# A change to a kernel

A Trainium2 kernel in raw Bass. Each change is traced through the code before it is run; then its result is given, and at the end why.

## The inputs

From the reference program:

~~~python
D_MODEL = 1024
BATCH = 1
SEQ = 256
DEPTH = 1
D_RNN = 1344
RNN_BLOCKS = 16
RNN_BLOCK_W = D_RNN // RNN_BLOCKS
RNN_CONV_W = 4
LRU_C = 8.0
N_HEADS = 16
N_KV = 4
HEAD_DIM = 64
GROUP = N_HEADS // N_KV
CMP_LEN = 32
CMP_STRIDE = 16
CMP_HIDDEN = 128
SEL_LEN = 64
N_SELECT = 16
WINDOW = 512
Q_BLOCK = 64
D_FF = 3 * D_MODEL
FFN_CONV_W = 3
EPS = 1e-6
NEG = -1e30
FORCE = 1e6
DEPTH_2 = 2
N_MIXERS = 4
N_HEADS_2 = D_MODEL // HEAD_DIM
ROPE_THETA = 10000.0
RMS_EPS = 1e-6
NEG_INF = -1e30
ATTN_QBLOCK = 128
MOBA_BLOCK = 256
MOBA_TOPK = 3
MOBA_QCHUNK = 32
MLA_HEADS = N_HEADS_2
MLA_Q_LORA = 3 * D_MODEL // 8
MLA_KV_LORA = D_MODEL // 4
MLA_NOPE = HEAD_DIM
MLA_ROPE = HEAD_DIM // 2
MLA_V = HEAD_DIM
DIL_GROUPS = ((128, 1), (512, 4), (2048, 16))
DIL_HEADS = N_HEADS_2
DIL_BLOCK = 128
SB_HEADS = N_HEADS_2
SB_QBLOCK = 128
D_FF_2 = ((8 * D_MODEL // 3 + 255) // 256) * 256
CONV_WIDTH = 3
_drawn_inputs = setup_inputs
def setup_inputs(seed=0):
    out = dict(first_inputs(seed))
    for name, value in second_inputs(seed + 1).items():
        if name != "x":
            out[name + "_2"] = value
    return out
def setup_inputs(seed=0):
    import zlib
    import numpy as np
    out = dict(_drawn_inputs(seed))
    spreads = {}
    factors = {'norm1_g': 5.21,
     'rg_b_a': 8.0,
     'rg_b_x': 8.0,
     'q_norm_g': 8.0,
     'k_cmp_norm_g': 8.0,
     'k_slc_norm_g': 8.0,
     'k_win_norm_g': 8.0,
     'cmp_pe_k': 8.0,
     'norm2_g': 3.007,
     'ffn_conv_b': 2.933,
     'norm_mix_2': 6.633,
     'norm_ffn_2': 3.029,
     'norm_final_2': 2.842,
     'b_q_norm_2': 8.0,
     'b_kv_norm_2': 8.0,
     'ffn_conv_b_2': 4.299}
    for name, (base, spread) in spreads.items():
        noise = np.random.default_rng([zlib.crc32(name.encode()), seed]).standard_normal(out[name].shape)
        drawn = base * np.exp(spread * noise) if base else spread * noise
        out[name] = jnp.asarray(drawn.astype(out[name].dtype))
    for name, factor in factors.items():
        out[name] = (out[name] * factor).astype(out[name].dtype)
    return out
~~~

## The kernel

This version passes the check below. Parts that the changes do not touch are left out, as marked.

~~~python
import collections
from contextlib import ExitStack
import numpy as np
import concourse.bass as bass
from concourse import mybir
F32 = mybir.dt.float32
F32R = mybir.dt.float32r
ALU = mybir.AluOpType
ACT = mybir.ActivationFunctionType
AX = mybir.AxisListType
P = 128
S = 256
TT = S // P
D = 1024
DT = D // P
D_RNN, RNN_BLOCKS = 1344, 16
BW = D_RNN // RNN_BLOCKS
RT = -(-D_RNN // P)
LRU_C = 8.0
NH, NKV, HD = 16, 4, 64
# ... lines 21 to 24 left out
QL, KVL, ROPE = 384, 256, 32
EPS = 1e-6
NEG = -1e30
RAW = 3
LATE = 3
RING = 6
WIN = 124
BODY = 6
# ... lines 33 to 35 left out
SLOTS = 4
def rnn_rows():
    out = np.zeros(D_RNN, np.int64)
# ... lines 39 to 46 left out
RNN_ROWS = rnn_rows()
def gate_blocks():
    out = []
    for m in range(RT):
        first = m - m % 2
        for gate in range(2):
            out += [(gate, m, k) for k in range(first, min(first + 2, RT))]
# ... lines 54 to 56 left out
STAGES = [("kvc", 4), ("rgate", RT), ("w1", 4), ("rx", RT), ("g", 1), ("lru", -(-len(GATES) // 8)), ("k", 4), ("q", 8),
          ("v", 4), ("yr", RT), ("mg", 16), ("ao", 8), ("wo", 8),
          ("ffn0", 3 * FFN_BLOCKS[0]),
          ("v1", 8), ("qk1", 16), ("wo1", 8), ("ffn1", 3 * FFN_BLOCKS[1]),
          ("c2", 6), ("uv", 2), ("ukq", 8), ("wo2", 8), ("ffn2", 3 * FFN_BLOCKS[2])]
BASE, N_CHUNKS = {}, 0
for _name, _n in STAGES:
    BASE[_name] = N_CHUNKS
    N_CHUNKS += _n
SIZE = dict(STAGES)
C2_ORDER = (3, 4, 5, 0, 1, 2)
QUERIES_AHEAD = 3
def latent_units():
    order = [("k", 0), ("k", 1)] + [("q", h) for h in range(QUERIES_AHEAD)]
    for i in range(NH):
        if i % 2 and i // 2 + 2 < DT:
            order.append(("k", i // 2 + 2))
        if i + QUERIES_AHEAD < NH:
            order.append(("q", i + QUERIES_AHEAD))
# ... lines 76 to 82 stand in the diff
         ("fcb1", FFN_BLOCKS[1]), ("fcw2", 3 * FFN_BLOCKS[2]), ("fcb2", FFN_BLOCKS[2]),
         ("ln2", 5)]
AT, N_SMALL = {}, 0
for _name, _n in SMALL:
    AT[_name] = (N_SMALL, _n)
    N_SMALL += _n
N_FIRST = AT["ident"][0]
TILE_STAGES = [("kvc", 4, "dve"), ("rgate", RT, "dve"), ("rx", RT, "dve"), ("lru", 2 * RT, "act"),
# ... lines 91 to 109 left out
def build(nc, weight_stream, small_in, x_in, out):
    with ExitStack() as ctx:
        def sb(name, shape, dt=F32):
            return ctx.enter_context(nc.sbuf_tensor(name, shape, dt))
        def sem(name):
            return ctx.enter_context(nc.semaphore(name))
        w_raw = sb("w_raw", [P, RAW, D])
# ... lines 117 to 127 left out
        arena = sb("arena", [P, 22904])
        bank = [ctx.enter_context(nc.psum_tensor(f"bank{i}", [P, 512], F32)) for i in range(8)]
        acc = bank[4:8]
        def par(name, a=0, n=None):
            at, size = AT[name]
            return small[:, at + a:at + (size if n is None else a + n)]
        def tiles(at, n, w=S):
            return arena[:, at:at + n * w].rearrange("p (k t) -> p k t", t=w)
        ident = par("ident")
        blk2 = par("blk2")
        ones = par("ones", 0, 1)
        eps_col = par("eps", 0, 1)
        eps64_col = par("eps", 1, 1)
        eps_sq_col = par("eps", 2, 1)
        squares = tiles(0, DT)
        x_norm = tiles(4096, DT)
        gelu_gate = tiles(0, RT)
        conv = tiles(2816, RT)
        r_gate = tiles(5632, RT)
        i_gate = tiles(8448, RT)
        decay = tiles(11264, RT)
        kv2 = tiles(2816, 8)
        windows = arena[:, 5632:5632 + CL // 2 * WIN]
        kv_scaled = tiles(8448, 4)
        rx_scaled = tiles(8448, 3)
# ... lines 153 to 156 left out
        q0 = tiles(14080, DT)
# ... lines 158 to 161 left out
        head_sq = tiles(22392, 2)
        y_rnn = tiles(0, DT)
        probs_t0 = tiles(2048, 4, 384)
        merge = tiles(4096, 16)
        cmp_p = arena[:, 8192:9216].rearrange("p (t h c) -> p t h c", t=TT, h=NH)
        probs0 = tiles(9216, 6, 384)
        cmp_s = arena[:, 11648:12128].rearrange("p (t h c) -> p t h c", t=TT, h=NH)
        cmp_pt = tiles(12288, 8, P)
        q1 = tiles(0, 8)
        k1 = arena[:, 2048:6144].rearrange("p (v k t) -> p v k t", v=2, k=8)
        v1 = arena[:, 6144:8192].rearrange("p (t c) -> p t c", t=TT)
        probs_t1 = tiles(8192, 4, 384)
        probs1 = tiles(9728, 6, 384)
# ... lines 175 to 180 stand in the diff
        probs_t2 = tiles(10240, 4, 384)
        probs2 = tiles(11776, 6, 384)
        c_raw = tiles(14336, 6)
        c_sq = tiles(15872, 5)
        c_norm = tiles(17152, 5)
        rope_a2 = tiles(18432, 2, 512)
        rope_b2 = tiles(19456, 2, 512)
        c64r = arena[:, 13824:14080]
        s64r = arena[:, 14080:14336]
        scaled_g = tiles(19456, 2)
        scaled_v = tiles(19968, 2)
        taps_g = tiles(20480, 2)
        taps_v = tiles(20992, 2)
        gelu_g = tiles(21504, 2)
        hidden = tiles(22016, 2)
# ... lines 196 to 213 left out
        chunk_loaded = [sem(f"chunk_loaded{i}") for i in range(RAW)]
# ... lines 215 to 226 left out
        acc_read = sem("accumulator_banks_read")
# ... lines 228 to 267 left out
        max_ready = sem("max_ready")
# ... lines 269 to 274 left out
        pv_done = sem("pv_done")
        cmp_scores = sem("cmp_scores")
        cmp_shifted = sem("cmp_shifted")
        cmp_probs = sem("cmp_probs")
        cmp_turned = sem("cmp_turned")
        cmp_copied = sem("cmp_copied")
        cmp_scaled = sem("cmp_probs_scaled")
        mg_scaled = sem("merge_gates_scaled")
# ... lines 283 to 289 stand in the diff
        c_std_ready = sem("latent_std_ready")
        c_rstd_ready = sem("latent_rstd_ready")
        c_spread = sem("latent_rstd_spread")
        c_normed = sem("latent_normed")
        k2_ready = sem("mla_rotated_keys_spread")
        keys_done = sem("mla_key_products")
        queries_done = sem("mla_query_products")
        keys_copied = sem("mla_keys_copied")
# ... lines 298 to 314 left out
        ACC_V, ACC_YR, ACC_WO, ACC_FFN0, ACC_V1, ACC_WO1, ACC_FFN1, ACC_V2, ACC_WO2, ACC_FFN2 = range(10)
# ... lines 316 to 327 left out
        MG_HALVES = 2 * (SIZE["mg"] - MG_EARLY)
        GATE_SPLITS = {0: 4, 1: 5, 2: 6, 3: 7, 4: 8, 5: 9, 7: 10, 9: 11, 11: 12, 13: 13, 15: 14, 17: 15}
        def latent_sums(which):
            return (bank[2] if which == 0 else acc[2])[:, 0:2]
        def latent_spread(which):
            return (bank[3] if which == 0 else acc[3])[:, 0:S]
        def query_bank(h):
            return bank[{0: 2, 2: 6}.get(h, 3)][:, 0:S]
        def key_bank(m):
            return bank[{0: 0, 1: 1}.get(m, 7)][:, 0:S]
# ... lines 338 to 341 left out
        def product_done(eng, kind, i):
            last = units_of(kind, i)[-1]
            if last % 8 == 7:
                eng.wait_ge(chunk_used, BASE["ukq"] + last // 8 + 1)
# ... lines 346 to 348 left out
        def latent_splits():
            out, at = collections.defaultdict(list), -1
            for q in range(-SIZE["uv"], SIZE["ukq"]):
                kind, i, _ = UNITS[max(8 * q + 7, 0)]
                at = max(at + 1, 2 * i - 3 if kind == "k" else i - QUERIES_AHEAD)
                out[at].append(BASE["ukq"] + q + RING)
            return out
# ... lines 356 to 362 stand in the diff
            def output(self, k):
                return self.outputs[k >= self.second and (k - self.second) % 2 == 0]
            def reused(self, k):
                return 1 if k > self.second else 0
        GATED_BANKS = Banks((0, 1, 2), (3, 4), (5,))
        LATER_BANKS = Banks((4, 5, 6), (0, 1), (2, 3), DT - 2)
        O_TILE = [[k for k in range(DT)], [k for k in range(DT)], [(5 + k) % RT for k in range(DT)]]
        def of(banks, i):
            return bank[banks[i % len(banks)]]
        def mg_bank(i):
            return bank[{0: 1, 2: 6, 3: 5}.get(i, 7 if i == 1 or i % 2 == 0 else 6)][:, 0:S]
# ... lines 374 to 380 left out
        def sum_banks(n):
            a, b = (bank[2], bank[3]) if n == 2 else (acc[0], acc[1])
# ... lines 383 to 387 left out
        def spread_bank(e):
            return bank[(0, 2, 3)[e % 3]]
# ... lines 390 to 394 left out
        def lru_posts(split, post):
            q = 0
            for t, (gate, m, _) in enumerate(LRU_GROUPS):
                post(t, gate, m)
                while q < SIZE["lru"] and (LRU_ENDS[t] >= 8 * q + 7 or t == len(LRU_GROUPS) - 1):
# ... lines 400 to 402 left out
        def _(sp):
            def load(c, turn=0, wait=True):
                if wait:
                    sp.wait_ge(low_ready, turn + c - RAW + 1)
                sp.dma_start(w_raw[:, c % RAW, :], weight_stream[turn + c]).then_inc(chunk_loaded[c % RAW], 16)
            for c in range(BODY):
                load(c, wait=c >= RAW)
# ... lines 410 to 417 stand in the diff
                load(c)
            for n, (k, size) in enumerate(LAST_PIECES[:-1]):
                sp.wait_ge(norm_ready, n + 1)
                sp.dma_start(out[:, k:k + size, :], x_norm[:, k:k + size, :]).then_inc(out_stored, 16)
            sp.wait_ge(out_stored, 16 * len(LAST_PIECES))
        @block.gpsimd
        def _(pool):
# ... lines 425 to 449 left out
            pool.wait_ge(rope_done, 17)
# ... lines 451 to 456 left out
        def _(pe):
            mm = nc.tensor.matmul
            def split_product(out_ap, c, col, high, low, start, stop):
                wh = w_high[:, c % RING, col:col + P]
                wl = w_low[:, c % RING, col:col + P]
                mm(out_ap, wh, high, start=start, stop=False, skip_group_check=True)
                mm(out_ap, wh, low, start=False, stop=False, skip_group_check=True)
                return mm(out_ap, wl, high, start=False, stop=stop, skip_group_check=True)
            def moving_product(out_ap, c, col, n, high, low, start, stop):
                wh = w_high[:, c % RING, col:col + n]
                wl = w_low[:, c % RING, col:col + n]
                mm(out_ap, high, wh, start=start, stop=False, skip_group_check=True)
                mm(out_ap, high, wl, start=False, stop=False, skip_group_check=True)
                return mm(out_ap, low, wh, start=False, stop=stop, skip_group_check=True)
            def chunk_here(c, turn=0):
                pe.wait_ge(low_ready, turn + c + 1)
            def tile_bank(t):
# ... lines 474 to 476 left out
                return bank[t % TILE_BANKS]
            def two_tiles(first, second, c, n):
                chunk_here(c + 1)
                for k in range(DT):
                    if k % 2 == 0:
                        pe.wait_ge(h_low_ready, H_N[n] + k // 2 + 1)
                    for out_ap, at in ((first, c), (second, c + 1)):
                        ins = split_product(out_ap, at, k * P, h_high[:, k, :], h_low[:, k, :], k == 0, k == DT - 1)
                        if k == DT - 1:
                            ins.then_inc(chunk_used, 1)
            def column_tiles(stage, high, low, h_wait=None, after=None, inside=None, norm=None, first=0):
# ... lines 488 to 491 left out
                for i in range(first if norm is None else 2, SIZE[stage]):
# ... lines 493 to 495 left out
                    for k in range(DT):
                        if i == 0 and h_wait:
                            h_wait(k)
                        last = split_product(b[:, 0:S], c, k * P, high[:, k, :], low[:, k, :],
# ... lines 500 to 502 left out
                    last.then_inc(chunk_used, 1)
                    if after:
                        after(i)
            def rows_of_bank(c, p, high, low, first, last):
                for m in (2 * p, 2 * p + 1):
                    ins = split_product(acc[p][:, (m % 2) * S:(m % 2 + 1) * S], c, m * P, high, low,
                                        first and m % 2 == 0, last)
                return ins
            def row_chunk(c, high, low, first=False, last=False):
                for p in range(4):
                    ins = rows_of_bank(c, p, high, low, first, last)
# ... lines 514 to 533 left out
            def norm_sums(n):
                if n:
                    pe.wait_ge(acc_read, 4 * ACC_OF_NORM[n] + 4)
# ... lines 537 to 546 left out
            def attention(n, items, q, k, v, probs, probs_t, use, ready, between, compressed=None, rows=True,
                          values_first=False):
                done, base, per_output = NH * n, NH // 2 * n, 2 if compressed else 1
                def scores(j):
# ... lines 551 to 555 left out
                    for i, t in (products[m] for m in order):
# ... lines 557 to 559 left out
                        at = slice(P * t, P * (2 * t + 1))
# ... lines 561 to 574 left out
                def values(j):
                    output, first = j // per_output, j % per_output == 0
# ... lines 577 to 579 left out
                    if first and compressed:
                        compressed(output, o)
                        first = False
# ... lines 583 to 622 left out
            def feed_forward(n, acc_use):
                base, s0, blocks = BASE[f"ffn{n}"], FFN_STEP0[n], FFN_BLOCKS[n]
                def gate_and_up(j, c, turn=0, more=0):
# ... lines 626 to 631 left out
                    for which, bank_read in enumerate((g_scaled, v_scaled)):
# ... lines 633 to 635 left out
                        for k in range(DT):
                            last = split_product(bank[2 * which + j % 2][:, 0:S], c + which, k * P,
                                                 h_high[:, k, :], h_low[:, k, :], k == 0, k == DT - 1)
                        last.then_inc(chunk_used, 1)
# ... lines 640 to 652 left out
                turns = (blocks - 3) // SLOTS
# ... lines 654 to 660 left out
                pe.wait_ge(hid_low, s0 + last)
                chunk_here(before)
                for pair in ((0, 1, 2), (3,)):
# ... lines 664 to 667 left out
                    if 0 in pair:
                        pe.wait_ge(hid_low, s0 + last + 1)
# ... lines 670 to 711 left out
            for t, (gate, m, blocks) in enumerate(LRU_GROUPS):
# ... lines 713 to 724 left out
                if t == 7:
                    pe.wait_ge(cmp_sq_ready, 1)
                    mm(acc[3][0:60, 0:1], cmp_ksq, blk2[:, 0:1], start=True, stop=True).then_inc(cmp_sumsq_ready, 1)
            def head_sums(e):
                pe.wait_ge(head_sq_ready, e + 1)
                if e == 0:
                    pe.wait_ge(acc_read, 4 * ACC_V + 2)
                for t in range(TT):
                    at = (t * 12 + e) * 2
# ... lines 734 to 748 left out
            def spread_roots(e):
                if e == 0:
                    pe.wait_ge(cmp_rstd_ready, 1)
                    mm(bank[0][:, 0:60], cmp_rstd[0:60, :].to_broadcast([60, P]), ident[0:60, 0:60],
# ... lines 753 to 758 left out
                for t in range(TT):
                    for j in range(2):
                        ins = mm(spread_bank(e)[HD * j:HD * (j + 1), t * P:(t + 1) * P],
# ... lines 762 to 765 left out
            for k in range(RT):
# ... lines 767 to 769 left out
                for p in (0, 3, 1, 2):
                    if k == 0 and p in (1, 2):
                        pe.wait_ge(acc_read, 4 * ACC_V + 2 + p)
# ... lines 773 to 776 left out
            def compressed_scores(t, e):
                dst = bank[0][:, (t * NH + 2 * e) * 16:(t * NH + 2 * e + 2) * 16]
                return mm(dst.rearrange("p (h c) -> p h c", h=2)[:, :, 0:NC], q0[:, e, t * P:(t + 1) * P],
# ... lines 780 to 798 left out
            for i in (1, 2):
                pe.wait_ge(acc_read, 4 * ACC_YR + i)
                merge_gates(i)
            pe.wait_ge(head_normed, 1 + 12)
            pe.wait_ge(acc_read, 4 * ACC_YR + 4)
            for i in (3, 4, 5, 6):
                merge_gates(i)
            def turn_compressed():
                pe.wait_ge(cmp_scaled, 1)
                for i in range(8):
                    ins = nc.tensor.transpose(bank[3 + i // 4][:, (i % 4) * P:(i % 4 + 1) * P],
# ... lines 810 to 822 left out
            def compressed_values(output, o):
                at = output % 2 * P
                for t in range(TT):
                    mm(o[:, t * P:(t + 1) * P], cmp_v[:, output // 2, at:at + P], cmp_pt[:, 4 * t + output // 2, :],
# ... lines 827 to 837 left out
            column_tiles("ao", r_high, r_low, first=3)
# ... lines 839 to 845 left out
            def values_all(stage, n_k, high, low, before=None, after=None, bank_read=None, inside=None):
                for k in range(n_k):
# ... lines 848 to 851 left out
                    for t in range(TT):
                        for half in range(2):
                            if k == 0 and bank_read is not None:
                                pe.wait_ge(acc_read, 4 * bank_read + 2 * t + half + 1)
                            ins = moving_product(acc[2 * t + half][:, :], c, half * 512, 512,
                                                 high[:, k, t * P:(t + 1) * P], low[:, k, t * P:(t + 1) * P],
                                                 k == 0, k == n_k - 1)
                        if t == TT - 1:
                            ins.then_inc(chunk_used, 1)
                        if inside:
                            inside(k, t)
                    if after:
                        after(k)
# ... lines 865 to 893 stand in the diff
                def free(p):
                    if p == 3:
                        if n == 2:
                            pe.wait_ge(rope_done, turned_keys)
                        else:
                            pe.wait_ge(keys_copied, turned_keys)
                    else:
# ... lines 901 to 904 left out
            def projection_parts(stage, j, part, high, low, h_wait, bank_free):
                for p, k in TAIL_PARTS.get((j, part), ()):
                    c = BASE[stage] + k
                    chunk_here(c)
                    h_wait(k)
                    if k == 0:
                        bank_free(p)
# ... lines 912 to 922 stand in the diff
            feed_forward(1, ACC_FFN1)
            def latent_norm_sums(which):
                first, last = ((0, 2), (3, 4))[which]
                pe.wait_ge(c_sq_ready, 2 - which)
                for t in range(TT):
                    for e in range(first, last + 1):
                        ins = mm(latent_sums(which)[:, t:t + 1], c_sq[:, e, t * P:(t + 1) * P], ones,
                                 start=e == first, stop=e == last)
                ins.then_inc(c_sumsq, 1)
            def latent_root_spread(which):
                pe.wait_ge(c_rstd_ready, 2 - which)
                for t in range(TT):
                    ins = mm(latent_spread(which)[:, t * P:(t + 1) * P],
# ... lines 936 to 966 left out
            def key_product(m):
                if m == 2:
                    pe.wait_ge(acc_read, 4 * ACC_V2 + 4)
# ... lines 970 to 974 left out
            def query_product(h):
                if h == 0:
                    pe.wait_ge(latent_low, 5)
                if h == 2:
                    pe.wait_ge(acc_read, 4 * ACC_V2 + 1)
                if h > 2:
                    pe.wait_ge(q2_copied, h)
                    pe.wait_ge(rope_done, 17 + h)
# ... lines 983 to 985 left out
            def queries_and_keys(h):
# ... lines 987 to 990 left out
                pe.wait_ge(rope_done, 17 + h + 1)
# ... lines 992 to 1001 left out
            def queries_keys_and_bank(h):
                queries_and_keys(h)
                if h < 2:
                    pe.wait_ge(acc_read, 4 * ACC_V2 + 2 + h)
# ... lines 1006 to 1016 left out
            for n, (k, size) in enumerate(LAST_PIECES):
                pe.wait_ge(x_squared, 4 * 6 + n + 1)
                for m in range(k, k + size):
                    for t in range(TT):
                        ins = mm(bank[2][:, t:t + 1], squares[:, m, t * P:(t + 1) * P], ones,
# ... lines 1022 to 1024 left out
            for t in range(TT):
                ins = mm(bank[3][:, t * P:(t + 1) * P], rstd_col[:, t:t + 1].to_broadcast([P, P]), ident,
# ... lines 1027 to 1029 left out
        def _(act):
            fn = nc.scalar.activation
            def split_high(c, i=None, steps=2):
                if c >= N_CHUNKS:
                    return
                turn, turn_dma = (0, 0) if i is None else (3 * steps * i, 16 * (3 * steps // RAW) * i)
                act.wait_ge(chunk_loaded[c % RAW], turn_dma + 16 * (c // RAW + 1))
                if c >= RING:
                    act.wait_ge(chunk_used, turn + c - RING + 1)
                fn(w_high[:, c % RING, :], w_raw[:, c % RAW, :], ACT.Copy).then_inc(high_ready, 1)
            def stage(name, post, count=None):
                for i in range(count or SIZE[name]):
# ... lines 1042 to 1057 left out
            def read_acc(p, ap, scale=1.0):
                fn(ap, acc[p][:, :], ACT.Identity, scale=scale).then_inc(acc_read, 1)
            def norm(n):
                for p in range(4):
                    if n == 0:
                        act.wait_ge(x_loaded[p], 16)
                    if n:
                        act.wait_ge(acc_read, 4 * ACC_OF_NORM[n] + p + 1)
# ... lines 1066 to 1119 left out
            def feed_forward(n):
                base, s0, blocks, both = BASE[f"ffn{n}"], FFN_STEP0[n], FFN_BLOCKS[n], n == 0
                func = ACT.Gelu_apprx_tanh if both else ACT.Gelu
                def tap(name, row, j):
                    at = AT[name][0] + row * blocks
# ... lines 1125 to 1152 left out
                turns = (blocks - 3) // SLOTS
# ... lines 1154 to 1165 left out
            fn(lru_t[0], par("lam"), ACT.Abs).then_inc(act_step, 1)
# ... lines 1167 to 1198 left out
            def rx(i):
                tile_read(act, "rx", i)
                fn(conv[:, i, :], rx_scaled[:, i % 3, :], ACT.Identity, scale=par("rcw", 3 * RT + i, 1),
                   bias=par("rcb", i, 1)).then_inc(tap_ready, 1)
# ... lines 1203 to 1228 left out
            def branch_gates():
                act.wait_ge(chunk_used, BASE["g"] + 1)
                for t in range(TT):
                    fn(stats[:, 200 + 48 * t:248 + 48 * t], acc[2][:, t * 64:t * 64 + 3 * NH],
                       ACT.Sigmoid, scale=rstd_col[:, t:t + 1]).then_inc(acc_read, 1)
# ... lines 1234 to 1265 left out
            for i in range(5):
                if i == 1:
                    act.wait_ge(chunk_used, BASE["v"] + SIZE["v"])
# ... lines 1269 to 1274 left out
            def spread_keys(e):
                act.wait_ge(head_normed, 1 + e + 1)
                branch, g = e // 2, 2 * (e % 2)
                for j in range(2):
                    own, other = slice(HD * j, HD * (j + 1)), slice(HD * (1 - j), HD * (2 - j))
# ... lines 1280 to 1300 left out
            def behind_gated(j, part):
                if part == 0:
                    if j == 0:
                        act.wait_ge(cmp_turned, 1)
                        fn(cmp_pt[:, 0:4, :], bank[3][:, :], ACT.Copy).then_inc(cmp_copied, 1)
# ... lines 1306 to 1323 left out
            act.wait_ge(chunk_used, BASE["v1"] + SIZE["v1"])
# ... lines 1325 to 1327 left out
            def rope_operand(n):
                act.wait_ge(chunk_used, BASE["qk1"] + n + 1)
                if n >= 2:
                    act.wait_ge(rope_done, n - 1)
                fn(rope_in[:, n % 2, :], qk_bank(n), ACT.Copy,
                   scale=1.0 if n % 2 else HD ** -0.5).then_inc(rope_in_ready, 1)
# ... lines 1334 to 1408 left out
            def squared(n):
                k, size = LAST_PIECES[n]
                act.wait_ge(acc_read, 4 * ACC_FFN2 + n + 1)
# ... lines 1412 to 1423 left out
            fn(std_col, bank[2][:, 0:TT], ACT.Sqrt, bias=eps_col, scale=1.0 / D).then_inc(std_ready, 1)
# ... lines 1425 to 1429 left out
        def _(dve):
# ... lines 1431 to 1436 left out
            def link(ins):
                dve.wait_ge(dve_step, mark(ins))
# ... lines 1439 to 1461 left out
            def norm(n):
                for p in range(5):
                    if p < 4 and n:
                        acc_bank_done(dve, n, p)
                        v.tensor_tensor(pieces(x, p), acc[p][:, :].rearrange("p (k t) -> p k t", k=2), pieces(x, p),
                                        ALU.add).then_inc(acc_read, 1)
# ... lines 1468 to 1492 left out
            def attention(n, items, probs_t, use, behind, odd_copies=False, per_output=1):
# ... lines 1494 to 1506 left out
                def copy_turned(i):
# ... lines 1508 to 1510 left out
                    v.tensor_copy(probs_t[:, i % 4, :], bank[use.turned[i % 2]][:, 0:3 * P]).then_inc(
                        (even_copied, odd_copied)[i % 2], 1)
                def output_low(j):
                    if j % per_output == per_output - 1:
                        which, k = max(n - 1, 0), j // per_output
                        at = O_TILE[which][k]
# ... lines 1517 to 1532 left out
            def feed_forward(n):
                base, s0, blocks, both = BASE[f"ffn{n}"], FFN_STEP0[n], FFN_BLOCKS[n], n == 0
                def tap(row, j):
                    at = AT[f"fcw{n}"][0] + row * blocks
# ... lines 1537 to 1543 left out
                def step(j, c, i=None):
# ... lines 1545 to 1549 left out
                    v.tensor_tensor(scaled_g[:, slot, :], bank[slot][:, 0:S], rstd[:, :], ALU.mult).then_inc(g_scaled, 1)
# ... lines 1551 to 1583 left out
                turns = (blocks - 3) // SLOTS
# ... lines 1585 to 1600 left out
            def window(which, groups):
# ... lines 1602 to 1605 left out
                for g in groups:
                    pairs = kv2[:, 4 * which + g, :].rearrange("p (n j) -> p j n", j=2)[:, 0, :]
                    for half in range(2):
                        src = pairs[:, 8 * half:8 * half + 8 * NC].rearrange("p (c j) -> p j c", j=8)
                        at = slice(8 * half, 8 * half + 8)
# ... lines 1611 to 1682 left out
            def heads(e):
# ... lines 1684 to 1688 left out
                if e < 4:
# ... lines 1690 to 1692 left out
                    for j in range(2):
                        rows = slice(HD * j, HD * (j + 1))
                        ins = v.tensor_scalar(k0[rows, branch, j, g + j, :], head_sq[rows, e % 2, :],
                                              par("hg", 2 + branch, 1)[rows, :], None, ALU.mult)
                else:
                    ins = v.tensor_scalar(q0[:, e - 4, :], head_sq[:, e % 2, :], par("hg", 0, 1), None, ALU.mult)
# ... lines 1699 to 1726 left out
            def normed_compressed():
                dve.wait_ge(head_spread, 1)
                for j in range(2):
                    rows = slice(HD * j, HD * (j + 1))
                    ins = v.tensor_tensor(cmp_k[rows, j, :], cmp_k[rows, j, :], bank[0][rows, 0:60], ALU.mult)
# ... lines 1732 to 1760 left out
            src = bank[0][:, :].rearrange("p (t h c) -> p t h c", t=TT, h=NH)
            masks = par("cmpmask").rearrange("p (t c) -> p t c", t=TT)
# ... lines 1763 to 1765 left out
            link(ins)
            link(v.tensor_reduce(cmp_max, cmp_s, AX.X, ALU.max))
# ... lines 1768 to 1773 left out
            link(v.tensor_reduce(cmp_sum, cmp_p[:, :, :, 0:NC], AX.X, ALU.add))
            link(v.reciprocal(cmp_max, cmp_sum))
            for t in range(TT):
                ins = v.scalar_tensor_tensor(cmp_sum[:, t, :], cmp_max[:, t, :], par("rowok", t, 1),
                                             nsa_gate[:, t, :, 0], ALU.mult, ALU.mult)
            link(ins)
# ... lines 1780 to 1784 left out
            def behind_gated(j, part):
                if part == 0:
                    if j == 0:
                        dve.wait_ge(cmp_turned, 1)
                        v.tensor_copy(cmp_pt[:, 4:8, :], bank[4][:, :].rearrange("p (a b) -> p a b", a=4)).then_inc(
# ... lines 1790 to 1797 left out
            def merged(i):
                dve.wait_ge(merge_gated, 3 + i // 4)
                v.tensor_tensor(merge[:, 8 + i, :], merge[:, 8 + i, :], tile("ao", i), ALU.mult).then_inc(tile_free["dve"], 1)
                link(v.tensor_tensor(merge[:, i, :], merge[:, i, :], y_rnn[:, i, :], ALU.mult))
# ... lines 1802 to 1809 left out
            feed_forward(0)
            norm(2)
            late_splits(BASE["v1"], LAG)
            inverse_roots(2)
            v.tensor_tensor(c64r, par("c64"), rstd[:, :], ALU.mult)
            link(v.tensor_tensor(s64r, par("s64"), rstd[:, :], ALU.mult))
            stage("v1", lambda i: None)
            def rope(n):
# ... lines 1818 to 1825 stand in the diff
                dve.wait_ge(chunk_used, BASE[name] + k + 1)
                split_low(BASE[name] + k + RING)
            def behind_block(j, part):
                n = QK_AHEAD + 2 * j + part - 1
                if n < SIZE["qk1"]:
                    rope(n)
            for n in range(QK_AHEAD - 1):
                rope(n)
# ... lines 1834 to 1845 left out
            def latents_normed(which, a, b):
                dve.wait_ge(c_spread, 2 - which)
                for n in range(a, b + 1):
                    if n < b:
                        e = LATENTS[n]
                        v.scalar_tensor_tensor(c_norm[:, e, :], c_raw[:, e, :], par("ln2", e, 1),
# ... lines 1852 to 1861 left out
            rows, other = slice(HD, HD + ROPE), slice(HD + ROPE, P)
            def turn_key():
                tile_read(dve, "c2", 2)
                v.tensor_tensor(rope_a2[rows, 0, 0:S], c_raw[rows, 5, :], par("cs32")[rows, :], ALU.mult)
                link(v.tensor_tensor(rope_b2[rows, 0, 0:S], c_raw[other, 5, :], par("cs32")[other, :], ALU.mult))
                v.tensor_tensor(c_raw[rows, 5, :], rope_a2[rows, 0, 0:S], rope_b2[rows, 0, 0:S], ALU.add)
                v.tensor_tensor(c_raw[other, 5, :], rope_a2[rows, 0, 0:S], rope_b2[rows, 0, 0:S],
                                ALU.add).then_inc(rope_done, 1)
            for i in range(SIZE["c2"]):
# ... lines 1871 to 1881 left out
            split_low(BASE["c2"] + SIZE["c2"] - 1 + RING)
            dve.wait_ge(chunk_used, BASE["uv"] + SIZE["uv"])
            def values_out(p):
                v.tensor_copy(v2[:, p // 2, (p % 2) * 512:(p % 2 + 1) * 512], acc[p][:, :]).then_inc(acc_read, 1)
            def query_rope(h):
                product_done(dve, "q", h)
                v.scalar_tensor_tensor(q2[HD:P, h, :], query_bank(h)[HD:P, :], (HD + ROPE) ** -0.5,
                                       par("cs32")[HD:P, :], ALU.mult, ALU.mult).then_inc(rope_done, 1)
# ... lines 1890 to 1908 left out
            for n, (k, size) in enumerate(LAST_PIECES):
                acc_bank_done(dve, 6, k // 2)
                src = acc[k // 2][:, k % 2 * S:(k % 2 + size) * S].rearrange("p (k t) -> p k t", k=size)
                v.tensor_tensor(x[:, k:k + size, :], src, x[:, k:k + size, :], ALU.add).then_inc(acc_read, 1)
# ... lines 1913 to 1915 left out
            for n, (k, size) in enumerate(LAST_PIECES):
                dve.wait_ge(out_scaled, k // 2 + 1)
                v.tensor_tensor(x_norm[:, k:k + size, :], x_norm[:, k:k + size, :],
                                bank[3][:, 0:S].unsqueeze(1).to_broadcast([P, size, S]),
                                ALU.mult).then_inc(norm_ready, 1)
def column_chunks(w, width=P):
    k, n = w.shape
    padded = np.zeros((k, -(-n // width) * width), w.dtype)
    padded[:, :n] = w
    return padded.reshape(k // P, P, -1, width).transpose(2, 1, 0, 3).reshape(-1, P, k // P * width)
def row_chunks(w):
    n, m = w.shape
    padded = np.zeros((-(-n // P) * P, m), w.dtype)
    padded[:n] = w
    return padded.reshape(-1, P, m)
def block_chunks(blocks):
    out = np.zeros((-(-len(blocks) // 8), P, 8, P), blocks[0].dtype)
# ... lines 1933 to 1941 left out
def spread_rnn(v):
    out = np.zeros((RT * P,) + v.shape[1:], v.dtype)
    out[RNN_ROWS] = v
    return out
def lay_out_weights(a):
# ... lines 1947 to 1951 left out
    for w in (a["rg_w_a"], a["rg_w_x"]):
        band = np.zeros((RT * P, RT * P), w.dtype)
        for n in range(RNN_BLOCKS):
            at = RNN_ROWS[n * BW:(n + 1) * BW]
            band[np.ix_(at, at)] = w[n]
# ... lines 1957 to 1967 left out
    parts = {
# ... lines 1969 to 1977 left out
        "qk1": np.stack([column_chunks(qkv[:, :D]), column_chunks(qkv[:, D:2 * D])], 1).reshape(16, P, D),
# ... lines 1979 to 1992 left out
    return np.concatenate([parts[name] for name, _ in STAGES])
def feature_tiles(v):
    padded = np.zeros(-(-v.shape[0] // P) * P, v.dtype)
    padded[:v.shape[0]] = v
    return padded.reshape(-1, P).T
def lay_out_small(a):
    out = np.zeros((P, N_SMALL), np.float32)
    def put(name, value):
        at, n = AT[name]
        out[:, at:at + n] = np.asarray(value).reshape(P, n)
    token, row = np.arange(S), np.arange(P)
    put("ident", np.eye(P))
    put("mask", np.concatenate([np.zeros((P, P)), np.where(row[None, :] <= row[:, None], 0.0, NEG)], 1))
    end = np.arange(NC) * CS + CL - 1
    t = np.arange(TT)[None, :] * P + row[:, None]
    put("cmpmask", np.where(end <= t[:, :, None], 0.0, NEG))
    put("rowok", t >= CL - 1)
    put("blk2", row[:, None] // HD == np.arange(2))
    put("ones", np.ones((P, 2)))
    put("eps", np.tile([EPS, HD * EPS, EPS * EPS], (P, 1)))
    def angles(dim):
        inv = (np.float32(10000.0) ** (-np.arange(0, dim, 2, dtype=np.float32) / np.float32(dim))).astype(np.float32)
# ... lines 2015 to 2032 stand in the diff
    put("rcw", np.concatenate([feature_tiles(spread_rnn(w)) for w in a["rnn_conv_w"]], 1))
    for name, key in (("rcb", "rnn_conv_b"), ("rba", "rg_b_a"), ("rbx", "rg_b_x"), ("lam", "lru_lambda")):
        put(name, feature_tiles(spread_rnn(a[key])))
    put("hg", np.stack([np.tile(a[n], 2) for n in ("q_norm_g", "k_cmp_norm_g", "k_slc_norm_g", "k_win_norm_g")], 1))
    for name, key in (("pek", "cmp_pe_k"), ("pev", "cmp_pe_v")):
        put(name, a[key].reshape(CL // 2, P).T)
    put("w2k", np.tile(a["cmp_w2_k"], (1, 2)))
    put("w2v", a["cmp_w2_v"])
    put("fcw0", np.concatenate([feature_tiles(w) for half in (slice(0, FF0), slice(FF0, None))
                                for w in a["ffn_conv_w"][:, half]], 1))
    put("fcb0", np.concatenate([feature_tiles(a["ffn_conv_b"][half]) for half in (slice(0, FF0), slice(FF0, None))], 1))
    for n in (1, 2):
        put(f"fcw{n}", np.concatenate([feature_tiles(w) for w in a["ffn_conv_w_2"][n - 1]], 1))
        put(f"fcb{n}", feature_tiles(a["ffn_conv_b_2"][n - 1]))
    put("ln2", np.concatenate([feature_tiles(a["b_q_norm_2"][0]), feature_tiles(a["b_kv_norm_2"][0])], 1))
# ... lines 2048 to 2064 left out
~~~

## The check

Each version is built for the chip and then run in the instruction-level simulator with its race detector on. The run must end, and the outputs must be finite and agree with the reference within bounds. A version can fail by a data race, a semaphore race, a deadlock, NaN or inf, wrong values, a read of memory that it has not written, or a refusal by the build. The simulator fills memory that was never written with NaN and refuses most reads of bytes that still belong to an earlier tile. The race detector takes semaphore waits and drains, with what follows from them, as order. Queue order serves between TensorE's matmuls and transposes, except in the row-tile case below; on another engine it does not order a compute instruction's write after an earlier compute instruction's read, whatever the distance. It also counts as data races, when nothing orders them, two engines on one PSUM bank and 32-partition quadrant, reads included; two matmuls from different row tiles of one tiling mode into one bank and quadrant; and two Pool instructions in which different Q7 cores both read or both write the same 16 partitions, the cores being counted from each operand's start partition. A wait on an engine's compute instruction covers its earlier compute instructions. Most reads of SBUF or PSUM bytes last written under another tensor's name are refused, padding included.

## Change 1, to the kernel above

~~~diff
--- before.py
+++ after.py
@@ -76,7 +76,7 @@
     return [(kind, i, part) for kind, i in order for part in range(2 if kind == "k" else 3)]
 UNITS = latent_units()
 SMALL = [("norm", 7 * DT), ("ones", 2), ("eps", 3), ("ident", 128), ("mask", 256), ("cmpmask", TT * NC), ("rowok", TT), ("blk2", 2),
-         ("c64", S), ("s64", S), ("rot64", P), ("cs32", S),
+         ("c64", S), ("s64", S), ("cs32", S),
          ("rcw", 4 * RT), ("rcb", RT), ("rba", RT), ("rbx", RT), ("lam", RT),
          ("hg", 4), ("pek", CL // 2), ("pev", CL // 2), ("w2k", P), ("w2v", HD),
          ("fcw0", 6 * FFN_BLOCKS[0]), ("fcb0", 2 * FFN_BLOCKS[0]), ("fcw1", 3 * FFN_BLOCKS[1]),
@@ -175,6 +175,7 @@
         rope_in = tiles(12288, 2)
         rope_a = tiles(12800, 2)
         rope_b = tiles(13312, 2)
+        rope_swap = tiles(11264, 2)
         q2 = tiles(0, NH)
         k2 = tiles(4096, NH)
         v2 = arena[:, 8192:10240].rearrange("p (t c) -> p t c", t=TT)
@@ -283,7 +284,7 @@
         merge_gated = sem("merge_gates_ready")
         z_ready = sem("merged_ready")
         rope_in_ready = sem("rope_operand_ready")
-        rope_turned = sem("rope_turned")
+        rope_swapped = [sem(f"rope_halves_swapped{i}") for i in range(2)]
         rope_done = sem("rope_done")
         c_sq_ready = sem("latent_squares_ready")
         c_sumsq = sem("latent_sumsq_ready")
@@ -356,7 +357,7 @@
         LATENT_SPLITS = latent_splits()
         QK_AHEAD = 3
         def qk_bank(n):
-            return bank[min(n, QK_AHEAD)][:, 0:S]
+            return bank[n if n < QK_AHEAD else (QK_AHEAD, 7)[n % 2 == 0]][:, 0:S]
         class Banks:
             def __init__(self, scores, turned, outputs, second=DT):
                 self.scores, self.turned, self.outputs, self.second = scores, turned, outputs, second
@@ -410,8 +411,23 @@
                 if c == 0:
                     for p in range(4):
                         sp.dma_start(pieces(x, p), x_in[:, 2 * p:2 * p + 2, :]).then_inc(x_loaded[p], 16)
+            def swap_halves(n):
+                sp.wait_ge(rope_in_ready, n + 1)
+                for at in range(0, P, HD // 2):
+                    other = at ^ HD // 2
+                    sp.dma_start(rope_swap[at:at + HD // 2, n % 2, :], rope_in[other:other + HD // 2, n % 2, :]).then_inc(
+                        rope_swapped[n % 2], 16)
             turns = N_CHUNKS // BODY
-            with sp.Fori(1, turns) as i:
+            with_swaps = BASE["qk1"] + RING + RAW
+            first, last = with_swaps // BODY, -(-(with_swaps + SIZE["qk1"]) // BODY)
+            with sp.Fori(1, first) as i:
+                for c in range(BODY):
+                    load(c, BODY * i)
+            for c in range(first * BODY, last * BODY):
+                if 0 <= c - with_swaps < SIZE["qk1"]:
+                    swap_halves(c - with_swaps)
+                load(c)
+            with sp.Fori(last, turns) as i:
                 for c in range(BODY):
                     load(c, BODY * i)
             for c in range(turns * BODY, N_CHUNKS):
@@ -865,29 +881,20 @@
             values_all("v1", DT, h_high, h_low, before=lambda k: pe.wait_ge(h_low_ready, H_N[2] + k // 2 + 1) if k % 2 == 0 else None,
                        after=lambda k: norm_sums(2) if k == 1 else None, bank_read=ACC_FFN0)
             pe.wait_ge(std_ready, 3)
-            def turn_rope(n):
-                if n == 0:
-                    pe.wait_ge(acc_read, 4 * ACC_V1 + 4)
-                pe.wait_ge(rope_in_ready, n + 1)
-                if n:
-                    pe.wait_ge(rope_done, n)
-                mm(bank[7][:, 0:S], par("rot64"), rope_in[:, n % 2, :], start=True, stop=True).then_inc(rope_turned, 1)
             def query_or_key(n):
                 c = BASE["qk1"] + n
                 chunk_here(c)
-                if n > QK_AHEAD:
-                    pe.wait_ge(rope_in_ready, n)
+                if n == QK_AHEAD + 1:
+                    pe.wait_ge(acc_read, 4 * ACC_V1 + 4)
+                if n > QK_AHEAD + 1:
+                    pe.wait_ge(rope_in_ready, n - 1)
                 for k in range(DT):
                     ins = split_product(qk_bank(n), c, k * P, h_high[:, k, :], h_low[:, k, :], k == 0, k == DT - 1)
-                    if n and k == DT // 2 - 1:
-                        turn_rope(n - 1)
                 ins.then_inc(chunk_used, 1)
             def next_queries_and_keys(j, part):
                 n = QK_AHEAD + 2 * j + part
                 if j < NH // 2 - 1 and part < 2 and n < SIZE["qk1"]:
                     query_or_key(n)
-                if (j, part) == (NH // 2 - 2, 1):
-                    turn_rope(SIZE["qk1"] - 1)
                 if j >= NH // 2 - 2:
                     projection_parts("wo1", j - NH // 2 + 2, part, *turned_operands(1), turned(1), score_bank_free(2, 16))
             def score_bank_free(n, turned_keys):
@@ -912,11 +919,15 @@
                     ins = rows_of_bank(c, p, high(k), low(k), k == 0, False)
                     if p == 0:
                         ins.then_inc(chunk_used, 1)
+            def rotated_and_bank(h):
+                pe.wait_ge(rope_done, 2 * (h // 2) + 2)
+                if h == 0:
+                    pe.wait_ge(acc_read, 4 * ACC_V1 + 3)
             for n in range(QK_AHEAD):
                 query_or_key(n)
             attention(2, NH // 2, lambda h, t: q1[:, h // 2, t * P:(t + 1) * P], lambda h: k1[:, 0, h // 2, :],
                       lambda h, t: v1[:, t, h * HD:(h + 1) * HD], probs1, probs_t1, LATER_BANKS,
-                      lambda h: pe.wait_ge(rope_done, 2 * (h // 2) + 2), next_queries_and_keys)
+                      rotated_and_bank, next_queries_and_keys)
             for k in range(3, DT - LATE):
                 projection_step("wo1", k, *turned_operands(1), turned(1))
             projection_end("wo1", *turned_operands(1), turned(1))
@@ -1818,8 +1829,8 @@
                 dve.wait_ge(rope_in_ready, n + 1)
                 a, b = rope_a[:, n % 2, :], rope_b[:, n % 2, :]
                 v.tensor_tensor(a, rope_in[:, n % 2, :], c64r, ALU.mult)
-                dve.wait_ge(rope_turned, n + 1)
-                link(v.tensor_tensor(b, bank[7][:, 0:S], s64r, ALU.mult))
+                dve.wait_ge(rope_swapped[n % 2], 64 * (n // 2 + 1))
+                link(v.tensor_tensor(b, rope_swap[:, n % 2, :], s64r, ALU.mult))
                 v.tensor_tensor((k1[:, 0, n // 2, :] if n % 2 else q1[:, n // 2, :]), a, b, ALU.add).then_inc(rope_done, 1)
                 split_low(BASE["qk1"] + n + RING)
             def projection_split(name, k):
@@ -2015,18 +2026,13 @@
         angle = (token.astype(np.float32)[None, :] * inv[:, None]).astype(np.float32)
         return np.tile(angle, (P // (dim // 2), 1))
     put("c64", np.cos(angles(HD)))
-    put("s64", np.sin(angles(HD)))
+    signs = np.where(row % HD < HD // 2, -1.0, 1.0).astype(np.float32)
+    put("s64", np.sin(angles(HD)) * signs[:, None])
     half = ROPE // 2
     turned = np.cos(angles(ROPE))
     turned[HD + ROPE:] = np.sin(angles(ROPE))[HD + ROPE:]
     turned[HD + ROPE:HD + ROPE + half] *= -1.0
     put("cs32", turned)
-    rot = np.zeros((P, P))
-    for at in range(0, P, HD):
-        for j in range(HD // 2):
-            rot[at + HD // 2 + j, at + j] = -1.0
-            rot[at + j, at + HD // 2 + j] = 1.0
-    put("rot64", rot)
     norms = [a["norm1_g"], a["norm2_g"], a["norm_mix_2"][0], a["norm_ffn_2"][0], a["norm_mix_2"][1],
              a["norm_ffn_2"][1], a["norm_final_2"]]
     put("norm", np.concatenate([feature_tiles(g) for g in norms], 1))
~~~

### Trace

1. The diff in order:
- SMALL drops `rot64` (P columns).
- New view `rope_swap = tiles(11264, 2)` in arena.
- Semaphore `rope_turned` becomes `rope_swapped[0..1]`.
- `qk_bank(n)`: n<3 gives bank n, then odd n bank 3 and even n bank 7.
- SP gains `swap_halves` (four 32-partition DMAs from `rope_in` to `rope_swap`) and splits its Fori in three.
- PE loses `turn_rope`; `query_or_key` gets new waits.
- `rotated_and_bank` adds an `acc_read` wait for h=0.
- DVE `rope` reads `rope_swap` instead of bank 7.
- Host: signs go into `s64`, and the `rot64` table goes.

2. Host values. The old matrix gave out[at+j] = -in[at+32+j] and out[at+32+j] = in[at+j]. The new one is in[row^32] times `s64`, with sign -1 for row%64<32. `at ^ HD // 2` parses as at ^ 32, so at=0,32,64,96 pairs with 32,0,96,64. The values agree. AT offsets are computed from names, so dropping `rot64` shifts consistently.

3. Does the swap semaphore count right? Each n posts 4×16=64 on `rope_swapped[n%2]`. n=0 waits 64, n=2 waits 128, n=15 waits 64×8=512. Could n+2's increments meet n's wait? Swap n+2 waits `rope_in_ready >= n+3`; ACT's operand n+2 first waits `rope_done >= n+1`, and that increment follows DVE's swap wait for n. So the two never overlap in flight. The full count is what the Trainium skill's DMA page asks for before the data is taken as landed. Closed.

4. Are the `rope_in` and `rope_swap` slots reused safely among the rope steps? ACT overwrites `rope_in[n%2]` with operand n+2 after `rope_done >= n+1`. DVE had by then waited for swap n's DMAs, which read the slot, and had read it itself. Swap n+2 writes `rope_swap[n%2]` behind the same `rope_done`. Closed inside rope.

5. SP order, possible deadlock. with_swaps = BASE[qk1]+9. Swap n stands before load BASE+9+n, which waits `low_ready >= BASE+n+7`, meaning chunk BASE+n+6 is split. `rope(n)` does `split_low(BASE+n+6)` after the swap wait. The load before swap n needs chunk BASE+n+5, split in rope(n-1). Swap n needs query n, whose chunk BASE+n was loaded long before, and for n >= 2 also rope step n-2. n=0: load BASE+8 needs chunk BASE+5, split before rope(0). n=15: swap 15, then load BASE+24 needs chunk BASE+21, split by rope(15). No cycle. The three loops cover 1..first-1, first*6..last*6-1 and last..turns-1, with no gap.

6. Query banks. n=4 is the first on bank 7, which is acc[3]; it waits `acc_read >= 4*ACC_V1+4`. n=5 on bank 3 waits `rope_in_ready >= 4`, meaning operand 3 has been read. n=6 on bank 7 waits 5, operand 4 read. n=15 waits 14, operand 13 read. Each two-step reuse is covered.

7. Waits lost with `turn_rope`: `acc_read` V1+4 at n=0, `rope_in_ready` n+1, and `rope_done` n. Score banks 4, 5, 6 are acc[0..2]; the new h=0 wait is V1+3, which covers these three. Turned banks 0 and 1 held queries 0 and 1; `rope_done >= 2` implies operands 0 and 1 were read. Output bank 2 held query 2; the scores of the pair h=2,3 wait `rope_done >= 4`. Bank 3 is an output from output 6 and last held query 15; scores of h=14 wait `rope_done >= 16`. The score/value interleave is in left-out lines, so these last two hold only if scores run ahead of values. Later wo1 on bank 7 waits `rope_done` 16.

8. Who else owns bytes 11264 onward of arena? `rope_swap` has 2 slots of 256: columns 11264 to 11776. `rope_in` is 12288..12800, `rope_a` 12800..13312, `rope_b` 13312..13824, c64r 13824. `v1` ends at 8192. `probs_t1 = tiles(8192, 4, 384)` ends at 9728. `probs1 = tiles(9728, 6, 384)` runs 9728 to 9728+2304 = 12032. Slot 4 is 11264..11648 and slot 5 is 11648..12032. So `rope_swap[0]` (11264..11520) lies in probs1 slot 4, and `rope_swap[1]` (11520..11776) straddles slots 4 and 5.

9. Are the two alive together? `probs1` is passed to `attention(2, ...)`. Only queries 0..2 run before it. `next_queries_and_keys(j, part)` issues n = 3+2j+part inside it: j=0 gives 3, 4; j=2 gives 7, 8; j=6 gives 15. `behind_block` puts rope(2+2j+part) in the same attention. Swaps 3 to 15 therefore run while probabilities are produced and turned. The index into probs1 is left out, but the view has six slots, three head pairs, so heads 4, 5 and 10, 11 reach slots 4 and 5 under rotation.

10. Does a wait separate them? Head 4's probabilities are written and later transposed by PE. `swap_halves(8)` waits only `rope_in_ready >= 9`, raised by ACT's operand copy of query 8. That covers earlier ACT instructions and what PE had done through query 8, not the transposes of head 4's probabilities that PE issues later. In the other direction, a probability write to slot 4 would need `rope_done` of the rope step that read `rope_swap`. The printed waits give `rope_done >= 2*(h//2)+2` before scores of head h: for h=4 that is 6, so rope steps 0..5 are done, but steps 6, 7, 8 fall around j=2 (rope 6, 7 at j=2). Swaps 6 and 7 write 11264..11776 with only `rope_in_ready` 7 and 8, raised around queries 6 and 7 (j=1 part 1, j=2 part 0). Nothing printed orders these DMA writes and DVE reads against the producers and readers of probs1 slots 4 and 5 for heads 4 and 5. The old code had no such buffer, as its turned operand lay in bank 7.

11. Other hazards of the new DMAs: a plain copy, same dtype, SBUF to SBUF, partition in dim 0, starts at multiples of 32, contiguous 256-column rows. Legal, and every byte of `rope_swap` is written before DVE reads it.

12. Weighing. Semaphore counts, loop order, signs and bank hand-offs hold. The placement of `rope_swap` over `probs1` slots 4 and 5 does not: DMA writes and attention accesses touch the same bytes with no ordering wait. Corrupted probabilities would also give wrong values, but the unordered access is met first. The forecast is a data race in SBUF during the second layer's first attention. The remaining doubt is the left-out slot index of probs1.

Verdict before the run: it fails with a data race (chance of passing: 10 in 100).

### Result

The version failed with a data race.

~~~text
RaceCondition: Single-core race (core 0)
WRITE(arena) without proper synchronization with prior op WRITE(arena) that updates rope_halves_swapped0 to 208, but this WRITE only waited on rope_halves_swapped0 >= 192. The prior op is SDMA packets on HWDGE queue of SP (qSPDynamicHW) engines 0,1,2,3,4,5,6,7,8,9,10,11,12,13,14,15 (#219 on engine 0).
Prior Instruction I-177 :  SP DMACopy wait:S[rope_operand_ready]>=7 out=[dt.float32@arena_set+11264:[[22904, 32], [1, 256]]] in=[dt.float32@arena_set+745216:[[22904, 32], [1, 256]]] queue=qSPDynamicHW mode=Copy oob_is_err=True cce_op=AluOpType.bypass single_packet=False ant_dge_precooked=False  update:S[rope_halves_swapped0]+=16
Current Instruction I-8957 : ACT Activation wait:S[max_ready]>=37 out=[dt.float32@arena_set+11264:[[22904, 128], [1, 128]], dt.float32@stats_set+332:[[464, 128], [1, 1]]] in=[dt.float32@bank5_set:[[512, 128], [1, 128]], dt.float32@stats_set+304:[[464, 128], [1, 1]], -1, 0] func=ActivationFunctionType.Exp 
~~~

## Trying a fix

Steps 8 to 10 found it. I-177, which waits for `rope_operand_ready` 7, is the first DMA of swap 6: three earlier even swaps make 192, and it makes 208. I-8957, an Exp, writes columns 11264 to 11392, slot 4 of `probs1`. A repair needs columns outside `probs1`.

~~~diff
--- before.py
+++ after.py
@@ -176,5 +176,5 @@
         rope_a = tiles(12800, 2)
         rope_b = tiles(13312, 2)
-        rope_swap = tiles(11264, 2)
+        rope_swap = tiles(14336, 2)
         q2 = tiles(0, NH)
         k2 = tiles(4096, NH)
~~~

Columns 14336 to 14848 lie behind `s64r` and meet no printed view of this attention. The earlier tenant, `q0`, was used before norm 2, on which query 0 and thus swap 0 depend. `c_raw` takes the columns after `feed_forward(1)`, behind rope step 15. The arena keeps its size. The gap from 12032 to 12288 holds only one slot. What remains is a left-out view that is live there, or a second fault hidden by the first. Chance of passing: 86 in 100.

The patched version passed the check.

The pass bears out the cause: with the view at 14336 the race report is gone. It does not show the chip's result, as the patched version was not run on one. The patch cures the overlap, adds no wait and gives up no part of the change. That no left-out view is live at 14336 to 14848 rested on unprinted lines; the pass supports it for the check.

## Why change 1 failed

The rule is the check's: a DMA's write and another engine's write to the same bytes need an order that comes from semaphore waits or drains. Before the change the turned operand lay in bank 7, so no printed rope step wrote over `probs1`. A chip is exposed too: the Trainium skill's DMA page lets only the full completion count show that data has landed, so either writer can overwrite the other's data before it is read.

The trace in hindsight. The forecast was right, by the right cause. Steps 8 to 10 decided it, and they hold. Step 9 rested on the left-out index into `probs1`; the Exp write at the start of slot 4 settles that this slot is used while swaps run. Step 7 left the output banks 2 and 3 open on left-out lines; the patched version keeps those lines and drew no report, which settles it for the check only.

To carry over. When a change puts a new view into a hand-laid arena, compute its column range against every view live in the same stage, last slots included, and find a wait that orders each overlapping pair.
